# A change to a kernel

A Trainium2 kernel in raw Bass. Each change is traced through the code before it is run; then its result is given, and at the end why.

## The inputs

From the reference program:

~~~python
D_MODEL = 1024
BATCH = 1
SEQ = 256
DEPTH = 2
EPS = 1e-6
HEAD_DIM = 64
ATT_HEADS = 4
ATT_WIDTH = ATT_HEADS * HEAD_DIM
DILATED_PATTERNS = ((128, 1), (512, 4), (2048, 16))
ATT_BLOCK = 128
REL_BUCKETS = 32
REL_MAX_DISTANCE = 2048
GLA_HEADS = 4
GLA_DK = 64
GLA_DV = 128
GLA_RANK = 16
GLA_TAU = 16.0
GLA_CHUNK = 64
CONV_CH = 256
CONV_WIDTH = 3
MIX_WIDTH = ATT_WIDTH + GLA_HEADS * GLA_DV + CONV_CH
SPLIT_SIZES = (ATT_WIDTH, ATT_WIDTH, ATT_WIDTH,
               GLA_HEADS * GLA_DK, GLA_HEADS * GLA_DK,
               GLA_HEADS * GLA_DV, GLA_HEADS * GLA_DV,
               GLA_RANK,
               CONV_CH, CONV_CH, CONV_CH)
IN_COLS = 3 * ATT_WIDTH + 2 * GLA_HEADS * GLA_DK + 2 * GLA_HEADS * GLA_DV + GLA_RANK + 3 * CONV_CH
FFN_DENSE = 2816
N_EXPERTS = 8
TOP_K = 2
FFN_EXPERT = 3584
N_DENSE = (DEPTH + 1) // 2
N_MOE = DEPTH // 2
kernel_name = "hybrid_dilated_gla_shortconv_moe"
_drawn_inputs = setup_inputs
def setup_inputs(seed: int = 0) -> dict:
    key = jax.random.key(seed)
    ks = jax.random.split(key, 20)
    f32 = jnp.float32
    def nrm(k, shape, fan_in):
        return jax.random.normal(k, shape, f32) * fan_in ** -0.5
    def gain(k, shape):
        return 1.0 + 0.02 * jax.random.normal(k, shape, f32)
    return {
        "x": jax.random.normal(ks[0], (BATCH, SEQ, D_MODEL), f32),
        "w_mix_in": nrm(ks[1], (DEPTH, D_MODEL, IN_COLS), D_MODEL),
        "w_mix_out": nrm(ks[2], (DEPTH, MIX_WIDTH, D_MODEL), MIX_WIDTH),
        "g_mix": gain(ks[3], (DEPTH, D_MODEL)),
        "rel_bias": 0.2 * jax.random.normal(ks[4], (REL_BUCKETS, ATT_HEADS), f32),
        "gla_w_gate": nrm(ks[5], (DEPTH, GLA_RANK, GLA_HEADS * GLA_DK), GLA_RANK),
        "gla_b_gate": 0.1 * jax.random.normal(ks[6], (DEPTH, GLA_HEADS * GLA_DK), f32),
        "gla_g_norm": gain(ks[7], (DEPTH, GLA_DV)),
        "conv_w": nrm(ks[8], (DEPTH, CONV_WIDTH, CONV_CH), CONV_WIDTH),
        "g_ffn": gain(ks[9], (DEPTH, D_MODEL)),
        "ffn_w1": nrm(ks[10], (N_DENSE, D_MODEL, FFN_DENSE), D_MODEL),
        "ffn_w3": nrm(ks[11], (N_DENSE, D_MODEL, FFN_DENSE), D_MODEL),
        "ffn_w2": nrm(ks[12], (N_DENSE, FFN_DENSE, D_MODEL), FFN_DENSE),
        "moe_router": nrm(ks[13], (N_MOE, D_MODEL, N_EXPERTS), D_MODEL),
        "moe_w1": nrm(ks[14], (N_MOE, N_EXPERTS, D_MODEL, FFN_EXPERT), D_MODEL),
        "moe_w3": nrm(ks[15], (N_MOE, N_EXPERTS, D_MODEL, FFN_EXPERT), D_MODEL),
        "moe_w2": nrm(ks[16], (N_MOE, N_EXPERTS, FFN_EXPERT, D_MODEL), FFN_EXPERT),
        "g_final": gain(ks[17], (D_MODEL,)),
    }
def setup_inputs(seed=0):
    import zlib
    import numpy as np
    out = dict(_drawn_inputs(seed))
    spreads = {}
    factors = {}
    for name, (base, spread) in spreads.items():
        noise = np.random.default_rng([zlib.crc32(name.encode()), seed]).standard_normal(out[name].shape)
        drawn = base * np.exp(spread * noise) if base else spread * noise
        out[name] = __import__('jax').numpy.asarray(drawn.astype(out[name].dtype))
    for name, factor in factors.items():
        out[name] = (out[name] * factor).astype(out[name].dtype)
    return out
~~~

## The kernel

This version passes the check below. Parts that the changes do not touch are left out, as marked.

~~~python
from contextlib import ExitStack
import numpy as np
import concourse.bass as bass
from concourse import mybir
F32 = mybir.dt.float32
F32R = mybir.dt.float32r
I32 = mybir.dt.int32
U8 = mybir.dt.uint8
ALU = mybir.AluOpType
ACT = mybir.ActivationFunctionType
AX = mybir.AxisListType.X
ds = bass.ds
P = 128
D = 1024
SEQ = 256
NT = SEQ // P
KD = D // P
# ... lines 18 to 20 left out
NH = 4
DV = 128
RANK = 16
# ... lines 24 to 27 left out
FC = 512
BLOCK = 2048
# ... lines 30 to 34 left out
SWEEPS = -(-(SEQ - 32 * LIGHT) // CAP) + 1
QUARTER = [256, 256, 256, 128]
STEPS = len(QUARTER)
# ... lines 38 to 40 left out
PER_EXPERT = 42
PER_SWEEP = PER_EXPERT * EXPERTS
FAR = -1.0e30
DILATED_PATTERNS = ((128, 1), (512, 4), (2048, 16))
# ... lines 45 to 55 stand in the diff
          (C_B, 512, 0, 4), (C_B, 512, 4, 4)]
OUT_ROWS = [0, 768, 256, 512]
N_IN = len(MIX_IN)
N_MIX = N_IN + len(OUT_ROWS)
DENSE_FULL = F_DENSE // FC
HALF = F_DENSE - DENSE_FULL * FC
N_DENSE_BLOCKS = 6 * DENSE_FULL + 3
BASE = [0, N_MIX + N_DENSE_BLOCKS]
DENSE0 = N_MIX
MOE0 = BASE[1] + N_MIX
SLOTS = 6
RAW_FIXED = 3
# ... lines 68 to 71 left out
def block_size(n):
    m = n - BASE[1] if n >= BASE[1] else n
    if m < N_IN:
        return MIX_IN[m][1] * MIX_IN[m][3]
    return BLOCK
def raw_plan():
    slot, use, before, count, last = {}, {}, {}, [0] * SLOTS, [None] * SLOTS
    for n in range(MOE0):
        m = n - BASE[1] if n >= BASE[1] else n
# ... lines 81 to 112 left out
def trunk(nc, x_in, w_mix_in, w_mix_out, g_mix, rel_bias, gla_w_gate, gla_b_gate, gla_g_norm, conv_w,
          g_ffn, ffn_w1, ffn_w3, ffn_w2, moe_router, moe_w2, g_final, moe_up,
          g_cols_in, consts_in, masks_in, onehot_in, out):
    raw_slot, raw_use, raw_before = raw_plan()
    ctx = ExitStack()
    with ctx:
        at = [(nc.sbuf_base + 31) // 32 * 32]
        def place(name, cols, dt=F32, offset=None):
# ... lines 121 to 127 left out
        raw = [place(f"raw{i}", BLOCK) for i in range(RAW_FIXED)]
        w_at = [at[0], at[0] + SLOTS * 4 * BLOCK]
        whi = [place(f"whi{i}", BLOCK, F32R) for i in range(SLOTS)]
        wlo = [place(f"wlo{i}", BLOCK, F32R) for i in range(SLOTS)]
# ... lines 132 to 135 left out
        f_hi = place("f_hi", KD * SEQ, F32R)
        f_lo = place("f_lo", KD * SEQ, F32R)
# ... lines 138 to 142 left out
        small = place("small", 224)
# ... lines 144 to 147 left out
        gr = place("gr", NT * NH * DV, offset=h_at + 4096)
# ... lines 149 to 154 left out
        av = place("av", 512)
# ... lines 156 to 205 left out
        pickT = place("pickT", GROUPS * SEQ, F32R, offset=h_at + 4 * D)
        diag = place("diag", SEQ, F32R, offset=h_at + 4 * D + 4 * GROUPS * SEQ)
# ... lines 208 to 221 left out
        sq, ms, rs = small[:, 0:2], small[:, 2:4], small[:, 4:6]
        sq8, ms8, rs8 = small[:, 8:16], small[:, 16:24], small[:, 24:32]
        top, neg, rsum, rinv = small[:, 32:40], small[:, 40:48], small[:, 48:56], small[:, 56:64]
        power = small[:, 64:72]
        conv_k = small[:, 72:84]
# ... lines 227 to 232 stand in the diff
        router_parts = router[:].rearrange("p (k i e) -> p k i e", k=KD, i=2)
        router_whole = setup_router[:].rearrange("p (k e) -> p k e", k=KD)
        small2 = nc.alloc_sbuf_tensor_at("small2", [P, 64], F32, offset=max(mix_end, dense_end, moe_end))
# ... lines 236 to 240 left out
        counts, load, rank = small[:, 8:16], small[:, 16:24], small[:, 24:32]
        limit = small[:, 32:40]
        ones = nc.alloc_sbuf_tensor_at("ones", [P, P], F32, offset=max(mix_end, dense_end, moe_end) + 320)
        psum = ctx.enter_context(nc.psum_tensor("psum", [P, 8 * 512], F32))
        bank = [psum[:, 512 * i:512 * (i + 1)] for i in range(8)]
        bias_dram = nc.dram_tensor("bias_by_distance", [P, NH * 512], F32).ap()
        bias_once = nc.dram_tensor("bias_once", [NH, 512], F32).ap()
        def sem(name):
# ... lines 249 to 255 stand in the diff
        consts_loaded, tables_loaded, params_loaded = sem("consts_loaded"), sem("tables_loaded"), sem("params_loaded")
        hot_loaded, first_gains, gains_loaded = sem("hot_loaded"), sem("first_gains"), sem("gains_loaded")
        gate_loaded = sem("gate_loaded")
        bias_ps, bias_sb, bias_stored, bias_loaded = (sem(n) for n in ("bias_ps", "bias_sb", "bias_stored", "bias_loaded"))
        ones_set, power_set, router_split = sem("ones_set"), sem("power_set"), sem("router_split")
        router_scaled = sem("router_scaled")
        masks_set, c_ps, c_sb, sums_set = sem("masks_set"), sem("c_ps"), sem("c_sb"), sem("sums_set")
# ... lines 263 to 269 stand in the diff
        pT_ps, pT_sb, atto_ps = sem("pT_ps"), sem("pT_sb"), sem("atto_ps")
        gv_ps, gv_sb, gr_ps, gr_sb, gr_silu = (sem(n) for n in ("gv_ps", "gv_sb", "gr_ps", "gr_sb", "gr_silu"))
        conv_sb, o_ps, sq8_sb, ms8_sb, rs8_sb, go_sb, go_ps, out_ps = (
            sem(n) for n in ("conv_sb", "o_ps", "sq8_sb", "ms8_sb", "rs8_sb", "go_sb", "go_ps", "out_ps"))
        mix_hi, mix_ready = sem("mix_hi"), sem("mix_ready")
        h1_ps, h3_ps, silu_sb, g_ready, gT_ps, gT_h, gT_ready, y_ps = (
            sem(n) for n in ("h1_ps", "h3_ps", "silu_sb", "g_ready", "gT_ps", "gT_h", "gT_ready", "y_ps"))
        logit_ps, gdiff_sb, gexp_sb, chosen_sb, place_ps, place_sb, count_sb, xn_h, xn_ready = (
            sem(n) for n in ("logit_ps", "gdiff_sb", "gexp_sb", "chosen_sb", "place_ps", "place_sb", "count_sb", "xn_h", "xn_ready"))
        moe_full = [sem(f"moe_full{i}") for i in range(RING)]
        moe_used, e_silu, e_g, e_gT = (sem(n) for n in ("moe_used", "e_silu", "e_g", "e_gT"))
        pick_sb, xe_ps, xe_act, xe_dve, pickT_sb = (
            sem(n) for n in ("pick_sb", "xe_ps", "xe_act", "xe_dve", "pickT_sb"))
        diag_sb, rows_ps = sem("diag_sb"), sem("rows_ps")
        counts_ps, counts_sb = sem("counts_ps"), sem("counts_sb")
        down_end, last_back = sem("down_end"), sem("last_back")
        y_sb, y_split, back_ps, added = (sem(n) for n in ("y_sb", "y_split", "back_ps", "added"))
        rel_set = sem("rel_set")
        act_step, dve_step = sem("act_step"), sem("dve_step")
        stored = sem("stored")
        def ident():
            return consts[:, K_ID:K_ID + P]
        def halves(tile_, i):
            return tile_.rearrange("p (n two h) -> p n two h", two=2, h=1 << i)
        def level_banks(n):
            o = 512 * (4, 2)[n % 2]
# ... lines 296 to 301 stand in the diff
        def blocks_done(sweep, p, turn=0):
            return PER_EXPERT * turn + (RING + PER_SWEEP * sweep + 2 * 4 + p + 1)
        def y_count(sweep, e, turn=0):
# ... lines 305 to 307 left out
        def banks(j, n):
            o = 3 * 512 * (j % 2)
            return psum[:, o:o + n * 512].rearrange("p (g c) -> p g c", g=n)
# ... lines 311 to 314 left out
        def down_rows(n):
            two = psum[:, 6 * 512:8 * 512].rearrange("p (g c) -> p g c", g=2)[:, :, 0:256]
            return two if n == LIGHT else psum[:, 6 * 512:6 * 512 + n * 256]
# ... lines 318 to 329 left out
        def two_rows(first, n, i):
            two = psum[:, 512 * first:512 * (first + n)].rearrange("p (b c) -> p b c", b=n)[:, :, 0:4 * CAP]
            return two.rearrange("p b (k c) -> p b k c", k=2)[:, :, :, CAP * i:CAP * (i + 1)]
        def hidden(engine, c, t, i, turn):
            if t == 0:
                engine.wait_ge((h1_ps, h3_ps)[i], turn + (c + 1))
            else:
                before = DENSE0 + 6 * c + 2 * (i + 1) if c < DENSE_FULL else DENSE0 + 6 * c - 2 + (i + 1)
                engine.wait_ge(block_used, 6 * turn + before)
        @block.sync
        def _(sp):
            def fill(n, src, rows, cols, turn=0, per=0, uses=0):
                s = raw_slot[n]
                before = raw_before[n]
                dst = raw[s][:, 0:rows * cols].rearrange("p (k c) -> p k c", k=rows)
                until = None if before is None else sp.lower_val(per * turn + before + 1)
                load = sp.dma_start(dst, src)
                if until is not None:
                    load.wait_op(lo_ready, until, "sem-ge")
                load.then_inc(raw_full[s], 16)
            def ktiles(w):
                return w.rearrange("(k p) c -> p k c", p=P)
            def mixer(l):
# ... lines 353 to 364 stand in the diff
                    fill(b + i, w[:, k:k + nk, c:c + nc_], nk, nc_)
                wo = w_mix_out[l]
                for i, r in enumerate(OUT_ROWS):
                    fill(b + N_IN + i, ktiles(wo[r:r + 2 * P, :]), 2, D)
            def dense_chunk(c, turn):
                n = DENSE0 + 6 * c
                cols = ds(turn * FC + c * FC, FC)
                for i, w in enumerate((ffn_w1, ffn_w3)):
                    for k in range(2):
                        if c == 0 and i == 1 and k == 1:
                            sp.wait_ge(mix_ready, 4)
                        fill(n + 2 * i + k, ktiles(w[0])[:, 4 * k:4 * k + 4, cols], 4, FC, turn, 6)
                for k in range(2):
                    rows = ffn_w2[0][ds(turn * FC + (c * FC + 2 * P * k), 2 * P), :]
                    fill(n + 4 + k, ktiles(rows), 2, D, turn, 6)
            def free_slot(f, turn):
                slot = ring_slot(f)
                if 1 <= f < EARLY:
                    sp.wait_ge(lo_ready, MOE0 - RAW_FIXED + f)
                elif EARLY <= f < EARLY + 6:
                    sp.wait_ge(block_used, MOE0 - SLOTS + 1 + (f - EARLY) // 2)
                elif EARLY + 6 <= f < EARLY + 6 + ARENA:
                    sp.wait_ge(go_ps, 4)
                elif EARLY + 6 + ARENA <= f < RING:
                    sp.wait_ge(block_used, MOE0 - SLOTS + 1 + (f - EARLY - ARENA) // 2)
                return ring[slot], f + 1
            def load_up(f, who, turn, j, some=None):
                nk = 1 if j < STEPS - 1 else 2
                for b in some or range(KD // nk):
# ... lines 394 to 396 left out
                    sp.dma_start(to[:, :], src.rearrange("p e c -> p (e c)")
                                 ).wait_op(moe_used, until, "sem-ge").then_inc(moe_full[ring_slot(f + b)], 16)
            def load_down(f, who, turn, j):
                w = moe_w2[0].rearrange("e (n p k) d -> n p e k d", p=P, k=4)
                for b in range(QUARTER[j] // 64):
# ... lines 402 to 404 left out
                    sp.dma_start(to[:, :], src
                                 ).wait_op(moe_used, until, "sem-ge").then_inc(moe_full[ring_slot(f + b)], 16)
            def expert(sweep, e, who, turn=0, last=False):
# ... lines 408 to 417 left out
                if sweep == 0 and isinstance(turn, int):
                    sp.wait_ge(count_sb, 1)
# ... lines 420 to 431 left out
            sp.dma_start(g_row[0:1, :], g_mix[0:1, :]).then_inc(first_gains, 16)
            for t in range(NT):
                sp.dma_start(x[:, t * D:(t + 1) * D], x_in[0, t * P:(t + 1) * P, :]).then_inc(x_loaded[t], 16)
            sp.dma_start(consts[:, 0:P], consts_in[:, 0:P]).then_inc(consts_loaded, 16)
# ... lines 436 to 447 left out
            sp.wait_ge(count_sb, 1)
            count = sp.value_load(most_int[0:1, 0:1], min_val=0, max_val=SEQ)
            with sp.If(count > CAP):
                for sweep in range(1, SWEEPS):
                    sweep_experts(sweep)
                sp.wait_ge(h_ready, 12)
            for t in range(NT):
                sp.wait_ge(h_ready, 8 + t + 1)
                sp.dma_start(out[0, t * P:(t + 1) * P, :], h[:, t * D:(t + 1) * D]).then_inc(stored, 16)
            sp.wait_ge(stored, 16 * NT)
        @block.gpsimd
        def _(pool):
# ... lines 460 to 462 left out
            def gate_weights(l):
                g = w_gate[:, 0:256]
                pool.dma_start(g[0:RANK, :], gla_w_gate[l]).then_inc(gate_loaded, 16)
                pool.dma_start(g[RANK:RANK + 1, :], gla_b_gate[l:l + 1, :]).then_inc(gate_loaded, 16)
# ... lines 467 to 524 left out
        def _(act):
            def split(n, turn=0, per=0):
                s, w = raw_slot[n], n % SLOTS
                size = block_size(n)
                act.wait_ge(raw_full[s], 16 * (per // SLOTS) * turn + 16 * raw_use[n])
                if n >= SLOTS:
                    late = 2 if n in (BASE[1] + 1, BASE[1] + 2) else 0
                    act.wait_ge(block_used, per * turn + n - SLOTS + 1 + late)
                nc.scalar.copy(whi[w][:, 0:size], raw[s][:, 0:size]).then_inc(hi_ready, 1)
            def norm_squares(i, t):
                act.wait_ge(x_ready, 2 * (i - 1) + t + 1) if i else act.wait_ge(x_loaded[t], 16)
                to = h[:, t * D:(t + 1) * D] if i != 3 else psum[:, 512 * (0 if t else 6):512 * (2 if t else 8)]
# ... lines 537 to 540 left out
            def turn_hi(i, t):
                for j in range(2):
                    act.wait_ge(hT_ps, 4 * i + 2 * t + j + 1)
                    nc.scalar.copy(quarter(f_hi, j, t), four(bank[2 * t + j])).then_inc(hT_hi, 1)
            step = [0]
            def link(ins):
                step[0] += 1
                ins.then_inc(act_step, 1)
                act.wait_ge(act_step, step[0])
            def mixer(l):
# ... lines 551 to 560 stand in the diff
                act.wait_ge(glr_ps, l + 1)
                act.wait_ge(ones_set, 3 + l)
                nc.scalar.copy(glr[0:RANK, :], bank[2][0:RANK, 0:256]).then_inc(glr_sb, 1)
                act.wait_ge(block_used, b + 5)
                nc.scalar.copy(cin[:], bank[3][:]).then_inc(cin_sb, 1)
# ... lines 566 to 569 left out
                nc.scalar.copy(qT[:], bank[0][:]).then_inc(qk_sb, 1)
                act.wait_ge(block_used, b + 7)
                nc.scalar.copy(kT[:], bank[1][:]).then_inc(qk_sb, 1)
# ... lines 573 to 575 left out
                nc.scalar.activation(z_a[:], z_b[:], ACT.Ln, bias=1.0).then_inc(ln_sb, 1)
# ... lines 577 to 579 left out
                nc.scalar.copy(log_hi[:], log_a[:]).then_inc(log_cast, 1)
                act.wait_ge(gv_ps, l + 1)
                nc.scalar.copy(gv[:, 0:512], bank[5][:]).then_inc(gv_sb, 1)
# ... lines 583 to 590 left out
                act.wait_ge(block_used, b + 9)
                nc.scalar.copy(gv[:, 512:1024], bank[6][:]).then_inc(gv_sb, 1)
# ... lines 593 to 604 left out
                nc.scalar.mul(gqT[:], bank[4][:], HD ** -0.5).then_inc(gqk_sb, 1)
                act.wait_ge(block_used, b + 11)
                nc.scalar.copy(gkT[:], bank[5][:]).then_inc(gqk_sb, 1)
                for j in range(3):
                    act.wait_ge(pT_ps, 3 * l + j + 1)
                    nc.scalar.copy(pT[:, 512 * j:512 * (j + 1)], bank[j][:]).then_inc(pT_sb, 1)
# ... lines 611 to 618 left out
                act.wait_ge(block_used, b + 13)
                act.wait_ge(atto_ps, l + 1)
                nc.scalar.copy(f_hi[:, 0:512], bank[0][:]).then_inc(mix_hi, 1)
                act.wait_ge(conv_sb, l + 1)
                nc.scalar.copy(f_hi[:, 512:1024], cy[:]).then_inc(mix_hi, 1)
                act.wait_ge(gr_sb, 2 * l + 2)
                nc.scalar.activation(gr[:], gr[:], ACT.Silu).then_inc(gr_silu, 1)
# ... lines 626 to 654 left out
            def d_gT(c, t, turn=0, width=FC):
                act.wait_ge(gT_ps, 2 * turn + 2 * c + t + 1)
                nc.scalar.copy(gT_hi[t][:, 0:width], bank[2 * t][:, 0:width]).then_inc(gT_h, 1)
            def dense_chunk(c, turn=0):
# ... lines 659 to 670 left out
                else:
                    split(n + 2)
                    split(BASE[1])
                    d_gT(c, 0, 0, width)
                    d_silu(c, 1, 0, width)
                    norm_squares(2, 0)
                    d_gT(c, 1, 0, width)
                    turn_hi(2, 0)
                    split(BASE[1] + 1)
                    split(BASE[1] + 2)
                    norm_squares(2, 1)
                    turn_hi(2, 1)
                    split(BASE[1] + 3)
                    split(BASE[1] + 4)
                    split(BASE[1] + 5)
            def silu(sweep, j, p, e, turn, n):
                act.wait_ge(moe_used, blocks_done(sweep, p + PER_EXPERT * e, turn))
                q = QUARTER[j]
                nc.scalar.activation(by_group(gate[j % 2][:], q, n), banks(j, n)[:, :, 0:q], ACT.Silu
                                     ).then_inc(e_silu, 1)
            def gathered(sweep, p):
                v = gathering(sweep, p)
                act.wait_ge(xe_ps, 2 * v + 1)
                if p in (-1, EXPERTS - 2):
                    nc.scalar.copy(xe[0][:, 0:4 * CAP], bank[3 if p < 0 else 0][:, 0:4 * CAP]).then_inc(xe_act, 1)
                    return
                for i in range(2):
                    to = xe[i][:, 0:4 * CAP].rearrange("p (b k c) -> p b k c", b=2, k=2)
                    ins = nc.scalar.copy(to, two_rows(0, 2, i))
                ins.then_inc(xe_act, 1)
            def expert(sweep, e, turn=0, last=False):
                for j, p in enumerate((-1, 7, 19, 27)):
                    silu(sweep, j, p, e, turn, groups(sweep, e))
                if last:
                    n = groups(sweep, e) - 1
                    act.wait_ge(down_end, sweep + 1)
                    nc.scalar.copy(y_hi[:, 0:256 * n], bank[6][:, 0:256 * n]).then_inc(y_sb, 1)
                    act.wait_ge(moe_used, blocks_done(sweep, PER_EXPERT * e + 33))
                    nc.scalar.copy(y_hi[:, 256 * n:256 * (n + 1)], bank[7][:, 0:256]).then_inc(y_sb, 1)
# ... lines 710 to 714 left out
                nc.scalar.copy(rows_of(y_hi, n), down_rows(n)).then_inc(y_sb, 1)
            def sweep_experts(sweep):
                gathered(sweep, -1)
                for e in range(EXPERTS - 1):
                    expert(sweep, e)
# ... lines 720 to 736 stand in the diff
            mixer(0)
            dense_chunk(0)
            dense_chunk(1)
# ... lines 740 to 756 left out
            count = act.value_load(most_int[0:1, 0:1], min_val=0, max_val=SEQ)
# ... lines 758 to 763 left out
        def _(dve):
# ... lines 765 to 769 left out
            def split(n, turn=0, per=0):
                s, w = raw_slot[n], n % SLOTS
                size = block_size(n)
                dve.wait_ge(hi_ready, per * turn + n + 1)
                nc.vector.tensor_tensor(wlo[w][:, 0:size], raw[s][:, 0:size], whi[w][:, 0:size].bitcast(F32),
                                        ALU.subtract).then_inc(lo_ready, 1)
            def rest(dst, src, hi, sem_in, value, sem_out):
                dve.wait_ge(sem_in, value)
                nc.vector.tensor_tensor(dst, src, hi.bitcast(F32), ALU.subtract).then_inc(sem_out, 1)
# ... lines 779 to 795 left out
            def ties():
                square = [P, EXPERTS, EXPERTS]
                first = gate[1][:, 0:EXPERTS * EXPERTS].rearrange("p (a b) -> p a b", a=EXPERTS)
# ... lines 799 to 808 left out
            def mixer(l):
# ... lines 810 to 812 left out
                dve.wait_ge(ln_sb, l + 1)
# ... lines 814 to 871 left out
                dve.wait_ge(gqk_sb, 2 * l + 2)
# ... lines 873 to 885 left out
                dve.wait_ge(cin_sb, l + 1)
# ... lines 887 to 910 left out
                dve.wait_ge(block_used, b + 13)
# ... lines 912 to 929 left out
                for j in range(2):
                    dve.wait_ge(mix_hi, 4 * l + 3 + j)
                    o = 1024 + 512 * j
                    nc.vector.scalar_tensor_tensor(f_lo[:, o:o + 512], bank[4 + j][:], gnorm[:, l:l + 1],
                                                   f_hi[:, o:o + 512].bitcast(F32), ALU.mult,
                                                   ALU.subtract).then_inc(mix_ready, 1)
# ... lines 936 to 938 left out
                for t in range(NT):
                    for j in range(2):
                        if t:
                            dve.wait_ge(block_used, b + N_MIX) if j else dve.wait_ge(out_half, l + 1)
# ... lines 943 to 968 left out
            def dense_chunk(c, turn=0):
# ... lines 970 to 981 left out
                else:
                    split(n + 2)
                    d_gT(c, 0, 0, width)
                    split(BASE[1])
                    d_mult(c, 1, 0, width)
                    for t in range(NT):
                        dve.wait_ge(y_ps, c + 1) if t == 0 else dve.wait_ge(block_used, BASE[1])
# ... lines 989 to 993 left out
                        if t == 0:
                            norm_row(2, 0)
                            d_gT(c, 1, 0, width)
                            turn_lo(2, 0)
                            split(BASE[1] + 1)
                    split(BASE[1] + 2)
                    norm(2, 1)
                    split(BASE[1] + 3)
                    split(BASE[1] + 4)
                    split(BASE[1] + 5)
            def pick_rows(*experts):
                for i, who in enumerate(experts):
                    for t in range(NT):
                        a = CAP * (2 * t + i)
# ... lines 1008 to 1022 left out
            def route():
# ... lines 1024 to 1043 left out
                for t in range(NT):
                    dve.wait_ge(xn_h, t + 1)
                    nc.vector.scalar_tensor_tensor(xn_lo[:, D * t:D * (t + 1)], h[:, D * t:D * (t + 1)], rs[:, t:t + 1],
                                                   xn_hi[:, D * t:D * (t + 1)].bitcast(F32), ALU.mult,
                                                   ALU.subtract).then_inc(xn_ready, 1)
# ... lines 1049 to 1120 left out
            def expert(sweep, e, turn=0, last=False):
# ... lines 1122 to 1145 left out
                for t in range(NT):
# ... lines 1147 to 1154 left out
                    if last and sweep in (0, SWEEPS - 1):
                        ins.then_inc(x_ready, 1)
                if last and sweep in (0, SWEEPS - 1):
# ... lines 1158 to 1160 left out
            def sweep_experts(sweep):
                if sweep:
                    for t in range(NT):
                        to = place1[:, EXPERTS * t:EXPERTS * (t + 1)]
                        link(nc.vector.tensor_tensor(to, to, limit, ALU.subtract) if sweep == 1 else
# ... lines 1166 to 1170 left out
                expert(sweep, EXPERTS - 1, last=True)
# ... lines 1172 to 1174 left out
                                  ones[:].rearrange("p (n c) -> p n c", n=1).broadcast_to([P, 4, P])).then_inc(warm_set, 1)
            nc.vector.memset(setup_rel[REL_BUCKETS:REL_BUCKETS + 1, 0:NH], 1.0).then_inc(rel_set, 1)
            nc.vector.memset(w_gate[0:32, :], 0.0).then_inc(ones_set, 1)
            ones_row(0)
# ... lines 1179 to 1194 stand in the diff
            nc.vector.tensor_tensor(router_whole, router_whole, by_tile, ALU.mult).then_inc(router_scaled, 1)
            for k in range(3, 6):
                split(k)
            dve.wait_ge(router_split, 1)
            nc.vector.tensor_tensor(router_parts[:, :, 1, :], router_whole, router_parts[:, :, 0, :].bitcast(F32),
                                    ALU.subtract).then_inc(router_split, 1)
# ... lines 1201 to 1218 left out
            count = dve.value_load(most_int[0:1, 0:1], min_val=0, max_val=SEQ)
# ... lines 1220 to 1228 left out
        def _(pe):
            mm = nc.tensor.matmul
            def split3(dst, a_hi, a_lo, b_hi, b_lo, start, stop):
                mm(dst, a_hi, b_hi, start=start, stop=False)
                mm(dst, a_hi, b_lo, start=False, stop=False)
                return mm(dst, a_lo, b_hi, start=False, stop=stop)
            def weights(n, k, cols, c0, c1):
                w = n % SLOTS
                return (whi[w][:, k * cols + c0:k * cols + c1], wlo[w][:, k * cols + c0:k * cols + c1])
            def rows(k, t):
                o = k * SEQ + t * P
                return f_hi[:, o:o + P], f_lo[:, o:o + P]
            def feats(k):
                return f_hi[:, k * SEQ:(k + 1) * SEQ], f_lo[:, k * SEQ:(k + 1) * SEQ]
            def turn_rows(i, t):
                pe.wait_ge(h_ready, 2 * i + t + 1) if i != 3 else pe.wait_ge(x_ready, 4 + t + 1)
                for k in range(KD):
                    ins = pe.transpose(bank[2 * t + k // 4][:, k % 4 * P:(k % 4 + 1) * P],
                                       (h if i != 3 else x)[:, t * D + k * P:t * D + (k + 1) * P], ident())
                    if k % 4 == 3:
                        ins.then_inc(hT_ps, 1)
            def by_feature(blocks, cols, outs, free=True):
                ks = [(n, k) for n, nk in blocks for k in range(nk)]
                for i, (bk, at_, c, signal) in enumerate(outs):
                    for j, (n, k) in enumerate(ks):
                        if i == 0 and k == 0:
                            pe.wait_ge(lo_ready, n + 1)
                        w_hi, w_lo = weights(n, k, cols, c, c + P)
                        f_h, f_l = feats(j)
                        ins = split3(bank[bk][:, at_:at_ + SEQ], w_hi, w_lo, f_h, f_l, j == 0, j == len(ks) - 1)
                        if free and i == len(outs) - 1 and k == dict(blocks)[n] - 1:
# ... lines 1260 to 1279 stand in the diff
                    if k == 0:
                        pe.wait_ge(lo_ready, n + 1)
                    w_hi, w_lo = weights(n, k, cols, 0, cols)
                    f_h, f_l = rows(j, t)
                    ins = split3(bank[bk][:, at_:at_ + cols], f_h, f_l, w_hi, w_lo, j == 0, j == len(ks) - 1)
                    if t == NT - 1 and k == dict(blocks)[n] - 1:
                        ins.then_inc(block_used, 1)
                if t == 0 and signal is not None:
                    ins.then_inc(signal, 1)
            def keep_warm(n):
                for _ in range(n):
                    mm(bank[6][:], sums[:, 4 * P:5 * P], sums[:, 5 * P:9 * P], start=True, stop=True)
            def bias_by_distance():
                pe.wait_ge(hot_loaded, 32)
                pe.wait_ge(rel_set, 1)
                mm(bank[4][0:NH, :], setup_rel[0:REL_BUCKETS + 1, 0:NH], setup_hot[0:REL_BUCKETS + 1, :],
                   start=True, stop=True).then_inc(bias_ps, 1)
            def spread_gains():
                pe.wait_ge(first_gains, 16)
                for j in range(2):
                    ins = mm(bank[6 + j][:], ones[0:1, :], g_row[0:1, 512 * j:512 * (j + 1)], start=True, stop=True)
                ins.then_inc(g_ps, 1)
            def warm_up(n):
                for _ in range(n):
                    mm(bank[3][:], warm[:, 0:P], warm[:], start=True, stop=True)
# ... lines 1305 to 1334 stand in the diff
                b = BASE[l]
                if l == 0:
                    first_values()
                    pe.wait_ge(bias_sb, 1)
                for t in range(NT):
# ... lines 1340 to 1349 stand in the diff
                pe.wait_ge(gate_loaded, 32 * (l + 1))
                for t in range(NT):
                    ins = mm(bank[7][:, 256 * t:256 * (t + 1)], glr[0:32, t * P:(t + 1) * P], w_gate[0:32, 0:256],
                             start=True, stop=True)
                ins.then_inc(z_ps, 1)
                pe.wait_ge(av_sb, l + 1)
                by_token([(b + 7, 4), (b + 8, 4)], 512, 0, 5, 0, gv_ps)
                pe.wait_ge(qk_sb, 2 * l + 2)
                pe.wait_ge(cin_sb, l + 1)
                for t in range(NT):
                    n = P * (t + 1)
                    for i in range(NH):
                        off, pr = head(i)
                        bk = ((0, 3), (1, 2))[t][i % 2]
                        ins = mm(bank[bk][:, pr * n:(pr + 1) * n], qT[off:off + HD, pr * SEQ + t * P:pr * SEQ + (t + 1) * P],
                                 kT[off:off + HD, pr * SEQ:pr * SEQ + n], start=True, stop=True)
                        if pr == 1:
                            ins.then_inc(att_ps, 1)
                pe.wait_ge(gr_sb, 2 * l + 2)
                by_token([(b + 7, 4), (b + 8, 4)], 512, 1, 6, 0, gv_ps)
                def decay_sums(pair):
                    if pair:
                        pe.wait_ge(decay_sb, 8 * l + 2 * pair)
                    for pr in range(2):
                        for t in range(NT):
                            o = bank[6 + pr][:, t * SEQ:(t + 1) * SEQ].rearrange("p (two t) -> p two t", two=2)
# ... lines 1376 to 1396 left out
                def level(n):
                    i = n - 1
                    if n == 0:
                        q, k = gqT[:], gkT[:]
                        pe.wait_ge(gqk_sb, 2 * l + 2)
# ... lines 1402 to 1420 left out
                def conv_part(out_, half):
                    n = b + 11 + half
                    pe.wait_ge(lo_ready, n + 1)
                    bk, at_ = 1, SEQ * (out_ % 2)
                    c = (2 * P, 3 * P, 0, P)[out_]
                    for k in range(4):
                        w_hi, w_lo = weights(n, k, 512, c, c + P)
# ... lines 1428 to 1432 left out
                    if out_ == 3:
                        ins.then_inc(block_used, 1)
                def project(j, t, ks=(0, 1)):
                    n = b + N_IN + j
                    pe.wait_ge(mix_ready, 4 * l + j + 1)
                    pe.wait_ge(lo_ready, n + 1)
                    for k in ks:
                        for half in range(2):
                            w_hi, w_lo = weights(n, k, D, 512 * half, 512 * (half + 1))
# ... lines 1442 to 1446 left out
                    if t and ks[-1] == 1:
                        ins.then_inc(block_used, 1)
# ... lines 1449 to 1516 left out
            def up(bk, f, blocks, width, waits, signal, between=None):
# ... lines 1518 to 1521 left out
                for w, nk, v in blocks:
                    if j and between is not None:
                        between()
                    pe.wait_ge(lo_ready, v)
                    for k in range(nk):
                        f_h, f_l = f(j)
                        w_hi, w_lo = (x_[w][:, k * width:(k + 1) * width] for x_ in (whi, wlo))
                        ins = split3(bank[bk][:, 0:width], f_h, f_l, w_hi, w_lo, j == 0, j == total - 1)
                        j += 1
                    if signal is None:
                        ins.then_inc(block_used, 1)
# ... lines 1533 to 1539 left out
            def down(y0, g_h, g_l, blocks, first, final, ready, v, signal):
                pe.wait_ge(ready, v)
                k0 = 0
                for i, (w, v_) in enumerate(blocks):
                    pe.wait_ge(lo_ready, v_)
# ... lines 1545 to 1551 left out
                    if signal is None:
                        ins.then_inc(block_used, 1)
# ... lines 1554 to 1600 left out
            def gather(v, first):
                def part(k, xn, t, start, stop):
                    a = t * D + k * P
                    return mm(bank[first + k // 4][:, k % 4 * CAP:(k % 4 + 1) * CAP], xn[:, a:a + P],
                              pick[:, 2 * CAP * t:2 * CAP * t + CAP], start=start, stop=stop, skip_group_check=True)
# ... lines 1606 to 1629 left out
            def turn_places(v, bk):
                pe.wait_ge(diag_sb, v + 1)
                mm(bank[bk][:, 0:SEQ], ones_r[:], diag[:], start=True, stop=True).then_inc(rows_ps, 1)
            def arrived(f, turn):
                pe.wait_ge(moe_full[ring_slot(f)], 16 * fills(f))
            def e_up(j, f, turn, rows_, some, n=GROUPS):
                q = QUARTER[j]
                nk = 1 if j < STEPS - 1 else 2
# ... lines 1638 to 1650 left out
            def e_down(sweep, j, f, e, turn, count):
# ... lines 1652 to 1654 left out
                for n in range(tiles):
# ... lines 1656 to 1658 left out
                    for g in range(count):
                        a = q_ * g + 32 * n
                        bk, at_ = down_place(g, count)
# ... lines 1662 to 1668 left out
            def last_down(sweep, f, e):
# ... lines 1670 to 1673 left out
                def group(b, g):
                    bk, at_ = down_place(g, count)
                    w = ring[ring_slot(f + b)]
                    for k in range(2):
                        a = QUARTER[j] * g + 32 * (2 * b + k)
                        for q in range(4):
                            o = 1024 * k + 256 * q
                            ins = mm(bank[bk][32 * q:32 * (q + 1), at_:at_ + 256],
                                     gT[j % 2][:, a:a + 32], w[:, o:o + 256], start=False, stop=b == blocks - 1 and k == 1,
                                     skip_group_check=True)
# ... lines 1684 to 1795 left out
            mm(bank[5][:, 8:16], after, chosen[:, 0:8], start=False, stop=True).then_inc(place_ps, 1)
            for t in range(NT):
                ins = mm(bank[7][:, 0:8], ones[:], chosen[:, 8 * t:8 * t + 8].bitcast(F32), start=t == 0, stop=t == NT - 1)
# ... lines 1799 to 1803 left out
            count = pe.value_load(most_int[0:1, 0:1], min_val=0, max_val=SEQ)
# ... lines 1805 to 1807 left out
_OUT_SHAPE = (1, SEQ, D)
def kernel(x, w_mix_in, w_mix_out, g_mix, rel_bias, gla_w_gate, gla_b_gate, gla_g_norm, conv_w, g_ffn,
# ... lines 1810 to 1812 left out
    given = dict(x=x, w_mix_in=w_mix_in, w_mix_out=w_mix_out, g_mix=g_mix, rel_bias=rel_bias, gla_w_gate=gla_w_gate,
# ... lines 1814 to 1816 left out
    taps = np.asarray(conv_w).reshape(DEPTH, 3, 2, P).transpose(3, 0, 2, 1).reshape(P, DEPTH * 6)
    given.update(conv_w=taps, gla_g_norm=np.asarray(gla_g_norm).T)
    cut = 4 * sum(QUARTER[:-1])
    w13 = np.stack([np.asarray(given.pop("moe_w1"))[0], np.asarray(given.pop("moe_w3"))[0]])
    whole = w13[..., :cut].reshape(2, EXPERTS, KD // 2, 2, P, STEPS - 1, cut // (STEPS - 1))
    whole = whole.transpose(1, 5, 2, 4, 3, 0, 6).reshape(EXPERTS, -1, P, 2, BLOCK)
# ... lines 1823 to 1828 stand in the diff
    nc = bacc.Bacc("TRN2", target_bir_lowering=False, num_devices=1, dynamic_dma_scratch_size=2048)
    arrays, args = {}, []
    for name, a in given.items():
        a = np.ascontiguousarray(a)
# ... lines 1833 to 1838 left out
~~~

## The check

Each version is built for the chip and then run in the instruction-level simulator with its race detector on. The run must end, and the outputs must be finite and agree with the reference within bounds. A version can fail by a data race, a semaphore race, a deadlock, NaN or inf, wrong values, a read of memory that it has not written, or a refusal by the build. The simulator fills memory that was never written with NaN and refuses most reads of bytes that still belong to an earlier tile.

## Change 1, to the kernel above

~~~diff
--- before.py
+++ after.py
@@ -45,11 +45,13 @@
 REL_BUCKETS = 32
 REL_MAX_DISTANCE = 2048
 C_AQ, C_AK, C_AV = 0, 256, 512
-C_GQ, C_GK, C_GV, C_GR = 768, 1024, 1280, 1792
-C_LR, C_IN, C_B, C_C = 2304, 2320, 2576, 2832
-MIX_IN = [(C_AV, 256, 0, 8),
+C_LR = 768
+C_GQ, C_GK, C_GV, C_GR = 784, 1040, 1296, 1808
+C_IN, C_B, C_C = 2320, 2576, 2832
+AV_COLS = 256 + RANK
+MIX_IN = [(C_AV, AV_COLS, 0, 4), (C_AV, AV_COLS, 4, 4),
           (C_GR, 512, 0, 4), (C_GR, 512, 4, 4),
-          (C_LR, 272, 0, 4), (C_LR, 272, 4, 4),
+          (C_IN, 256, 0, 8),
           (C_AQ, 512, 0, 4), (C_AQ, 512, 4, 4),
           (C_GV, 512, 0, 4), (C_GV, 512, 4, 4),
           (C_GQ, 512, 0, 4), (C_GQ, 512, 4, 4),
@@ -227,6 +229,7 @@
         gnorm = small[:, 84:86]
         logit = small[:, 88:104]
         g_cols = small[:, 184:192]
+        glr_rows = small[:, 192:224]
         hot1, hot2, place_of, by_sign = small[:, 104:120], small[:, 120:136], small[:, 136:152], small[:, 152:168]
         gdiff, gexp, g1, g2 = small[:, 176:178], small[:, 178:180], small[:, 180:182], small[:, 182:184]
         chosen = nc.alloc_sbuf_tensor_at("chosen", [P, 16], F32R, offset=router_at + 256)
@@ -249,7 +252,6 @@
             return ctx.enter_context(nc.semaphore(name))
         raw_full = [sem(f"raw_full{i}") for i in range(SLOTS)]
         hi_ready, lo_ready, block_used = sem("hi_ready"), sem("lo_ready"), sem("block_used")
-        raw_first, hi_first, lo_first = sem("raw_first"), sem("hi_first"), sem("lo_first")
         bias_spread, out_half = sem("bias_spread"), sem("out_half")
         warm_set, g_ps = sem("warm_set"), sem("g_ps")
         x_loaded = [sem(f"x_loaded{t}") for t in range(NT)]
@@ -263,7 +265,7 @@
         x_ready, squares, means, roots, h_ready = (sem(n) for n in ("x_ready", "squares", "means", "roots", "h_ready"))
         hT_ps, hT_hi, hT_ready = sem("hT_ps"), sem("hT_hi"), sem("hT_ready")
         q_ps, glr_ps, gq_ps, z_ps = (sem(n) for n in ("q_ps", "glr_ps", "gq_ps", "z_ps"))
-        qk_sb, glr_sb, cin_sb, gqk_sb, av_sb, ln_sb = (sem(n) for n in ("qk_sb", "glr_sb", "cin_sb", "gqk_sb", "av_sb", "ln_sb"))
+        qk_sb, glr_rows_sb, glr_sb, cin_sb, gqk_sb, av_sb, ln_sb = (sem(n) for n in ("qk_sb", "glr_rows_sb", "glr_sb", "cin_sb", "gqk_sb", "av_sb", "ln_sb"))
         log_ready, log_cast, log_split = sem("log_ready"), sem("log_cast"), sem("log_split")
         e_ps, decay_sb, level_sb, s_ps, s_sb = (sem(n) for n in ("e_ps", "decay_sb", "level_sb", "s_ps", "s_sb"))
         att_ps, logits_sb, top_sb, exp_sb, prob_ready = (sem(n) for n in ("att_ps", "logits_sb", "top_sb", "exp_sb", "prob_ready"))
@@ -296,6 +298,8 @@
             return psum[:, o:o + 1024]
         def quarter(f, j, t):
             return f[:, 4 * j * SEQ:4 * (j + 1) * SEQ].rearrange("p (k s) -> p k s", k=4)[:, :, t * P:(t + 1) * P]
+        def values_of(c0, c1):
+            return psum[:, 5 * 512:8 * 512].rearrange("p (b c) -> p b c", b=3)[:, 0:3:2, c0:c1]
         def four(b):
             return b[:].rearrange("p (k s) -> p k s", k=4)
         block = ctx.enter_context(nc.Block())
@@ -353,12 +357,6 @@
                 b = BASE[l]
                 w = ktiles(w_mix_in[l])
                 for i, (c, nc_, k, nk) in enumerate(MIX_IN):
-                    if l == 0 and i == 0:
-                        sp.dma_start(raw[raw_slot[0]][:, 0:4 * nc_].rearrange("p (k c) -> p k c", k=4),
-                                     w[:, 0:4, c:c + nc_]).then_inc(raw_first, 16)
-                        sp.dma_start(raw[raw_slot[0]][:, 4 * nc_:8 * nc_].rearrange("p (k c) -> p k c", k=4),
-                                     w[:, 4:8, c:c + nc_]).then_inc(raw_full[raw_slot[0]], 16)
-                        continue
                     if l == 0 and i == 3:
                         sp.dma_start(setup_sums[:], consts_in[:, K_LEV:]).then_inc(tables_loaded, 16)
                         sp.dma_start(consts[:, P:], consts_in[:, P:K_LEV]).then_inc(tables_loaded, 16)
@@ -551,10 +549,12 @@
                 b = BASE[l]
                 act.wait_ge(gr_ps, l + 1)
                 nc.scalar.copy(gr[:, 0:512], bank[4][:]).then_inc(gr_sb, 1)
-                act.wait_ge(block_used, b + 1)
-                nc.scalar.copy(av[:], bank[5][:]).then_inc(av_sb, 1)
+                act.wait_ge(block_used, b + 2)
+                nc.scalar.copy(glr_rows.rearrange("p (t c) -> p t c", t=NT), values_of(256, AV_COLS)
+                               ).then_inc(glr_rows_sb, 1)
+                nc.scalar.copy(av[:].rearrange("p (t c) -> p t c", t=NT), values_of(0, 256)).then_inc(av_sb, 1)
                 split(b + 6)
-                act.wait_ge(block_used, b + 3)
+                act.wait_ge(block_used, b + 4)
                 nc.scalar.copy(gr[:, 512:1024], bank[6][:]).then_inc(gr_sb, 1)
                 split(b + 7)
                 split(b + 8)
@@ -720,17 +720,13 @@
                 expert(sweep, EXPERTS - 1, last=True)
             for t in range(NT):
                 norm_squares(0, t)
-            act.wait_ge(raw_first, 16)
-            nc.scalar.copy(whi[0][:, 0:1024], raw[raw_slot[0]][:, 0:1024]).then_inc(hi_first, 1)
+            split(0)
             turn_hi(0, 0)
-            act.wait_ge(raw_full[raw_slot[0]], 16)
-            nc.scalar.copy(whi[0][:, 1024:2048], raw[raw_slot[0]][:, 1024:2048]).then_inc(hi_ready, 1)
+            split(1)
             turn_hi(0, 1)
             act.wait_ge(bias_ps, 1)
             nc.scalar.copy(setup_bias[0:NH, :], bank[4][0:NH, :]).then_inc(bias_sb, 1)
-            split(1)
-            split(2)
-            for k in range(3, 6):
+            for k in range(2, 6):
                 split(k)
             act.wait_ge(router_scaled, 1)
             nc.scalar.copy(router_parts[:, :, 0, :], router_whole).then_inc(router_split, 1)
@@ -1179,16 +1175,10 @@
             nc.vector.memset(small2[:, 56:57], 0.0).then_inc(moe_used, RING)
             for t in range(NT):
                 norm_row(0, t)
-            first = raw[raw_slot[0]]
-            dve.wait_ge(hi_first, 1)
-            nc.vector.tensor_tensor(wlo[0][:, 0:1024], first[:, 0:1024], whi[0][:, 0:1024].bitcast(F32),
-                                    ALU.subtract).then_inc(lo_first, 1)
-            dve.wait_ge(hi_ready, 1)
-            nc.vector.tensor_tensor(wlo[0][:, 1024:2048], first[:, 1024:2048], whi[0][:, 1024:2048].bitcast(F32),
-                                    ALU.subtract).then_inc(lo_ready, 1)
+            split(0)
+            split(1)
             turn_lo(0, 0)
             turn_lo(0, 1)
-            split(1)
             split(2)
             dve.wait_ge(params_loaded, 80)
             by_tile = g_cols.rearrange("p (k e) -> p k e", e=1).broadcast_to([P, KD, EXPERTS])
@@ -1260,20 +1250,22 @@
                             ins.then_inc(block_used, 1)
                     if signal is not None:
                         ins.then_inc(signal, 1)
-            def by_token_parts(n, nk, cols, t, bk, at_, i):
-                o = bank[bk][:, at_:at_ + cols]
-                pe.wait_ge(lo_ready, n + 1)
-                for k in range(nk):
+            def by_token_parts(n, t, bk, i):
+                o = bank[bk][:, 0:AV_COLS]
+                def w(k):
+                    return weights(n + k // 4, k % 4, AV_COLS, 0, AV_COLS)
+                for k in range(KD):
                     if k % 4 == 0:
+                        pe.wait_ge(lo_ready, n + k // 4 + 1)
                         pe.wait_ge(hT_hi, 4 * i + 2 * t + k // 4 + 1)
-                    w_hi, w_lo = weights(n, k, cols, 0, cols)
+                    w_hi, w_lo = w(k)
                     mm(o, rows(k, t)[0], w_hi, start=k == 0, stop=False)
                     mm(o, rows(k, t)[0], w_lo, start=False, stop=False)
                 pe.wait_ge(hT_ready, 4 * i + 2 * t + 2)
-                for k in range(nk):
-                    ins = mm(o, rows(k, t)[1], weights(n, k, cols, 0, cols)[0], start=False, stop=k == nk - 1)
-                if t == NT - 1:
-                    ins.then_inc(block_used, 1)
+                for k in range(KD):
+                    ins = mm(o, rows(k, t)[1], w(k)[0], start=False, stop=k == KD - 1)
+                    if t == NT - 1 and k % 4 == 3:
+                        ins.then_inc(block_used, 1)
             def by_token(blocks, cols, t, bk, at_, signal):
                 ks = [(n, k) for n, nk in blocks for k in range(nk)]
                 for j, (n, k) in enumerate(ks):
@@ -1305,30 +1297,30 @@
             def first_values():
                 def part(t, ks, f, w, first=False, last=False):
                     for k in ks:
-                        ins = mm(bank[5][:, 256 * t:256 * (t + 1)], f[:, k * SEQ + t * P:k * SEQ + (t + 1) * P],
-                                 w[:, 256 * k:256 * (k + 1)], start=first and k == 0, stop=last and k == KD - 1,
-                                 skip_group_check=True)
-                    return ins
+                        ins = mm(bank[(5, 7)[t]][:, 0:AV_COLS], f[:, k * SEQ + t * P:k * SEQ + (t + 1) * P],
+                                 w[k // 4][:, AV_COLS * (k % 4):AV_COLS * (k % 4 + 1)], start=first and k == 0,
+                                 stop=last and k == KD - 1, skip_group_check=True)
+                        if last and t == NT - 1 and k % 4 == 3:
+                            ins.then_inc(block_used, 1)
                 turn_rows(0, 0)
-                pe.wait_ge(hi_first, 1)
+                pe.wait_ge(hi_ready, 1)
                 pe.wait_ge(hT_hi, 1)
-                part(0, range(4), f_hi, whi[0], first=True)
+                part(0, range(4), f_hi, whi, first=True)
                 turn_rows(0, 1)
-                pe.wait_ge(lo_first, 1)
-                part(0, range(4), f_hi, wlo[0])
+                pe.wait_ge(lo_ready, 1)
+                part(0, range(4), f_hi, wlo)
                 pe.wait_ge(hT_hi, 3)
-                part(1, range(4), f_hi, whi[0])
-                part(1, range(4), f_hi, wlo[0])
+                part(1, range(4), f_hi, whi, first=True)
+                part(1, range(4), f_hi, wlo)
                 bias_by_distance()
-                pe.wait_ge(lo_ready, 1)
+                pe.wait_ge(lo_ready, 2)
                 for t in range(NT):
                     pe.wait_ge(hT_hi, 2 * t + 2)
-                    part(t, range(4, KD), f_hi, whi[0])
-                    part(t, range(4, KD), f_hi, wlo[0])
+                    part(t, range(4, KD), f_hi, whi)
+                    part(t, range(4, KD), f_hi, wlo)
                 for t in range(NT):
                     pe.wait_ge(hT_ready, 2 * t + 2)
-                    ins = part(t, range(KD), f_lo, whi[0], last=True)
-                ins.then_inc(block_used, 1)
+                    part(t, range(KD), f_lo, whi, last=True)
             def head(i):
                 return 64 * (i % 2), i // 2
             def mixer(l):
@@ -1340,10 +1332,13 @@
                     if l:
                         if t:
                             turn_rows(2, t)
-                        by_token_parts(b, 8, 256, t, 5, 256 * t, 2 * l)
-                    by_token([(b + 1, 4), (b + 2, 4)], 512, t, (4, 6)[t], 0, gr_ps)
-                by_feature([(b + 3, 4), (b + 4, 4)], 272,
-                           [(2, 0, 0, glr_ps), (3, 0, RANK, None), (3, SEQ, RANK + P, None)])
+                        by_token_parts(b, t, (5, 7)[t], 2 * l)
+                    by_token([(b + 2, 4), (b + 3, 4)], 512, t, (4, 6)[t], 0, gr_ps)
+                by_feature([(b + 4, 8)], 256, [(3, 0, 0, None), (3, SEQ, P, None)])
+                pe.wait_ge(glr_rows_sb, l + 1)
+                for t in range(NT):
+                    ins = pe.transpose(bank[2][0:RANK, t * P:(t + 1) * P], glr_rows[:, RANK * t:RANK * (t + 1)], ident())
+                ins.then_inc(glr_ps, 1)
                 by_feature([(b + 5, 4), (b + 6, 4)], 512,
                            [(0, 0, 0, None), (0, SEQ, P, q_ps), (1, 0, 2 * P, None), (1, SEQ, 3 * P, None)])
                 pe.wait_ge(glr_sb, l + 1)
@@ -1823,6 +1818,9 @@
     end = w13[..., cut:].reshape(2, EXPERTS, KD // 4, 2, 2, P, F_EXPERT - cut)
     end = end.transpose(1, 2, 5, 3, 0, 4, 6).reshape(EXPERTS, -1, P, 2, BLOCK)
     given.update(moe_up=np.concatenate([whole, end], axis=1))
+    w_in = np.asarray(w_mix_in)
+    given.update(w_mix_in=np.concatenate([w_in[..., :768], w_in[..., 2304:2304 + RANK], w_in[..., 768:2304],
+                                          w_in[..., 2304 + RANK:]], axis=-1))
     given.update(g_cols=np.asarray(g_ffn)[1].reshape(KD, P).T)
     c, m, o = shape_constants()
     given.update(shape_consts=c, shape_masks=m, shape_buckets=o)
~~~

### Trace

1. The diff in order.
- Column constants: `C_LR` moves to 768. `MIX_IN` now starts AV+LR (272 cols, k 0-3), AV+LR (k 4-7), GR, GR, IN (256 cols, 8 k-tiles).
- `glr_rows = small[:, 192:224]` is new.
- Semaphores `raw_first`, `hi_first`, `lo_first` go and `glr_rows_sb` comes.
- `values_of` views PSUM banks 5 and 7.
- SP drops the split load of block 0.
- ACT mixer: waits become b+2 and b+4, with a new copy to `glr_rows`.
- ACT and DVE prologues: plain `split(0)`, `split(1)`.
- PE: `by_token_parts` spans two blocks. `first_values` uses banks 5 and 7. The mixer order changes and two transposes go to bank 2.
- Host: `w_mix_in` columns are permuted.

2. Host columns and block count. The new order is 0:768, the 16 LR columns, then old 768:2304, then the rest. GQ becomes 784, GK 1040, GV 1296, GR 1808, and IN stays at 2320. AV at 512 with 272 columns covers 512:784, which is V then LR. The first five entries were 1+2+2 and are now 2+2+1, so the 13 inputs, `N_MIX` = 17 and `BASE[1]` = 17+33 = 50 are unchanged. Sizes 1088 and 2048 fit `BLOCK`. This agrees.

3. `first_values`. Is every bank started and every block released once? Bank 5 starts with `part(0, ..., first=True)` at k=0, and bank 7 with `part(1, ..., first=True)`. Width 272 fits one bank. The slices `w[k // 4][:, AV_COLS * (k % 4):...]` select `whi[0]` for k 0-3 and `whi[1]` for k 4-7. In the last part with t=1, k=3 raises `block_used` to 1 and k=7 to 2. The count is right.

4. Layer 0 prologue order. PE needs `hi_ready` 1, `hT_hi` 1, `lo_ready` 1, `hT_hi` 3, then `lo_ready` 2. ACT does `split(0)`, `turn_hi(0, 0)`, `split(1)`, `turn_hi(0, 1)`, then waits `bias_ps`. DVE does both splits and then the `turn_lo` calls. PE's `turn_rows(0, 1)` waits only `h_ready` 2, so `hT_ps` 3 and 4 arrive. `bias_by_distance` needs nothing later than `hT_hi` 3 and `lo_ready` 1. Layer 0 moves on.

5. Bank 7. Spread gains were written there. The t=1 values follow `turn_rows(0, 1)`, which waits `h_ready` 2. The reader inside `norm_row` is left out, so its exact read is not visible. Later, `z` overwrites bank 7 after `pe.wait_ge(glr_sb, l + 1)`. That copy stands behind the `av` copy on ACT, whose queue the Trainium skill's TensorE page calls strict FIFO. The code's own counts such as `qk_sb, 2 * l + 2` depend on the same queue order.

6. `glr_rows`. It is written after `block_used` b+2 and read by PE after `glr_rows_sb` l+1. The transpose input is [128, 16] F32 and the output is bank 2 rows 0:16, columns 128t. Bank 2 last held `turn_rows(.., 1)` data, which `hT_ready` 4i+4 shows consumed. Other users of `small[:, 192:224]` may be in lines left out, and no clash is shown.

7. Mixer, l=0. After `first_values`, PE waits `bias_sb` and runs `by_token` on blocks 2 and 3 for t=0. ACT continues `for k in range(2, 6): split(k)` after the bias copy, with no wait on PE's mixer. DVE follows with splits 2 to 5. GR completes, `block_used` reaches 4, and `by_feature([(b + 4, 8)], ...)` raises it to 5 on k=7 of the last output. The ACT waits b+2, b+4 and b+5 match these values.

8. Mixer, l=1, b=50. PE's first trip, t=0: `if t: turn_rows(2, t)` is skipped. `by_token_parts(50, 0, 5, 2)` waits `lo_ready` 51 and 52 (blocks 50 and 51). Then `by_token([(52, 4), (53, 4)], 512, 0, 4, 0, gr_ps)` runs `if k == 0: pe.wait_ge(lo_ready, n + 1)`, so it waits `lo_ready` 53 and then 54. In the old layout this trip needed only blocks 50, 51 and 52. Does block 53 arrive before PE reaches t=1?

9. The splits of layer 1's blocks stand in ACT's dense tail, which the diff does not touch: `split(BASE[1])`, ..., `turn_hi(2, 0)`, `split(BASE[1] + 1)`, `split(BASE[1] + 2)`, `norm_squares(2, 1)`, `turn_hi(2, 1)`, `split(BASE[1] + 3)`. Block 53 is therefore copied to `whi` only after `turn_hi(2, 1)`. That call begins with `act.wait_ge(hT_ps, 4 * i + 2 * t + j + 1)` = 8+2+0+1 = 11.

10. Who raises `hT_ps` to 11? Each `turn_rows` adds 2. The calls for (0,0), (0,1), (1,0), (1,1) and (2,0) bring it to 10. The eleventh comes from `turn_rows(2, 1)`, which in layer 1 stands at `if t: turn_rows(2, t)` for t=1, after the t=0 `by_token` on the same PE queue. The LDWEIGHTS pull-ahead in the Trainium skill's TensorE page does not carry transposes past a semaphore wait, since MATMULs stay in program order.

11. Can `lo_ready` reach 54 another way? DVE's `split(n)` waits `hi_ready` n+1 and increments once per block. `split(53)` needs `hi_ready` 54, which ACT's `split(53)` alone supplies after 53 earlier copies. DVE's `split(BASE[1] + 3)` also stands behind `norm(2, 1)`. No early increment is printed.

12. The cycle closes. PE holds at `lo_ready` 54 before `turn_rows(2, 1)`. ACT holds at `hT_ps` 11 before `split(53)`. DVE holds at `hi_ready` 54. The old t=0 trip stopped at block 52, which ACT split before `turn_hi(2, 1)`, so moving GR from b+1, b+2 to b+2, b+3 creates the cycle.

13. Weighing. Column layout, start flags, release counts and the layer 0 prologue hold. Bank 7 reuse and the `small` columns rest partly on unseen lines. The layer 1 cycle among PE, ACT and DVE does not depend on timing and is met on every schedule. The forecast is a hang at the start of layer 1's mixer.

Verdict before the run: it deadlocks (chance of passing: 4 in 100).

### Result

The version deadlocked.

~~~text
DeadlockException: Deadlock detected!
simulate(): machine quiescent with 53 timeline(s) still parked — deadlock:
  core 0 I-10660: parked on SemWait { wait: SyncWait { sync_type: semaphore, id: 107, ant_name: Some("lo_ready"), wait_mode: sem_ge_imm, wait_value: Some(54), wait_reg: None }, receive_overhead_ns: 29 }
  core 0 I-1067
~~~

## Trying a fix

Steps 8 to 12 found this fault: `lo_ready` at `Some(54)` is PE's wait for block 53 in the t=0 `by_token`; the message is cut after that. A repair can raise `hT_ps` 11 before that wait. Moving `turn_rows(2, 1)` ahead of `by_token` does so without reordering ACT or DVE.

~~~diff
--- before.py
+++ after.py
@@ -1331,7 +1331,7 @@
                 for t in range(NT):
                     if l:
-                        if t:
-                            turn_rows(2, t)
                         by_token_parts(b, t, (5, 7)[t], 2 * l)
+                        if t == 0:
+                            turn_rows(2, 1)
                     by_token([(b + 2, 4), (b + 3, 4)], 512, t, (4, 6)[t], 0, gr_ps)
                 by_feature([(b + 4, 8)], 256, [(3, 0, 0, None), (3, SEQ, P, None)])
~~~

`turn_rows(2, 1)` now needs only `h_ready` 6, which DVE raises after `split(52)`, so `hT_ps` reaches 12, ACT passes `turn_hi(2, 1)`, and block 53 is split. Counts and banks stay the same; banks 2 and 3 are still guarded by `h_ready`. Layer 0 keeps its order. What remains open is layer 1's new use of bank 7 and `small[:, 192:224]`, whose other users may stand in left-out lines. A pass is likely. Chance of passing: 84 in 100.

The patched version passed the check.

The pass confirms that the cycle is gone and that the check finds no second fault behind it; the patched version was not run on a chip. It cures the fault and keeps the change. In layer 1 it gives up the t=0 GR product as work ahead of the `h_ready` 6 wait. Moving `split(BASE[1] + 3)` ahead of `turn_hi(2, 1)` on ACT and of `norm(2, 1)` on DVE is another place to cut the cycle. That DVE raises `h_ready` 6 after `split(52)` rests on left-out bodies.

## Why change 1 failed

The rule comes from the code: a semaphore wait cannot pass if its increment is queued behind that wait's own result. In the earlier kernel the t=0 trip of layer 1 used blocks 50 to 52, all split before `turn_hi(2, 1)`, so PE could reach `turn_rows(2, 1)`. The Trainium skill's page on debugging hangs names unsatisfiable semaphore waits, so a chip would hang too (not run).

The trace in hindsight. Steps 8 to 10 decided it. The message names no engine for the parked wait, so that it is PE's follows from step 8 and is likely, not shown; a load in `fill` can wait for the same value.

Step 12's "DVE holds at `hi_ready` 54" is not supported: as step 11 itself says, `split(BASE[1] + 3)` stands behind `norm(2, 1)`. DVE likely parks inside that call, whose body is left out. The cycle between PE and ACT stands without it.

Step 5's last sentence is false: `qk_sb, 2 * l + 2` waits for both copies of the layer, so that count does not depend on their order in the queue.

Step 10's count of 10 rests on calls of `turn_rows` in left-out lines, though it fits the formula in `turn_hi`.

Step 13's doubts on bank 7 and `small` were not settled by the deadlock. The patched version leaves both uses as the change made them, and its pass shows no clash in the check.

To carry over. When a change alters which blocks a product needs, as here where cutting one weight in two moved the next blocks by one, recount in every layer which block each product waits for, and compare that with where the other engines' queues split it relative to waits on the same engine's later work.
